# A change to a kernel

A Trainium2 kernel in Tile. Each change is traced through the code before it is run; then its result is given, and at the end why.

## The inputs

From the reference program:

~~~python
D_MODEL = 1024
BATCH = 1
SEQ = 256
DEPTH = 2
HEAD_DIM = 128
MOBA_HEADS = 4
RET_HEADS = 4
MOBA_BLOCK = 256
MOBA_TOPK = 3
MOBA_QCHUNK = 32
RET_CHUNK = 128
CONV_WIDTH = 3
PEER_HEADS = 8
PEER_NKEYS = 128
PEER_NEXPERTS = PEER_NKEYS * PEER_NKEYS
PEER_TOPK = 16
PEER_DKEY = 256
PEER_TOKCHUNK = 128
ROPE_THETA = 10000.0
EPS = 1e-6
N_EVEN = (DEPTH + 1) // 2
N_ODD = DEPTH // 2
MOBA_W = MOBA_HEADS * HEAD_DIM
RET_W = RET_HEADS * HEAD_DIM
EVEN_SPLITS = (MOBA_W, MOBA_W, MOBA_W, RET_W, RET_W, RET_W, RET_W)
EVEN_IN = sum(EVEN_SPLITS)
EVEN_OUT_IN = MOBA_W + RET_W
kernel_name = "moba_retention_shortconv_peer_hybrid"
_drawn_inputs = setup_inputs
def setup_inputs(seed: int = 0) -> dict:
    key = jax.random.key(seed)
    ks = jax.random.split(key, 16)
    f32 = jnp.float32
    nrm = lambda k, shape, sc: jax.random.normal(k, shape, f32) * sc
    return {
        "x": nrm(ks[0], (BATCH, SEQ, D_MODEL), 1.0),
        "norm_mix": 1.0 + nrm(ks[1], (DEPTH, D_MODEL), 0.02),
        "norm_ffn": 1.0 + nrm(ks[2], (DEPTH, D_MODEL), 0.02),
        "even_w_in": nrm(ks[3], (N_EVEN, D_MODEL, EVEN_IN), D_MODEL ** -0.5),
        "even_w_out": nrm(ks[4], (N_EVEN, EVEN_OUT_IN, D_MODEL), EVEN_OUT_IN ** -0.5),
        "odd_w_in": nrm(ks[5], (N_ODD, D_MODEL, 3 * D_MODEL), D_MODEL ** -0.5),
        "odd_conv": nrm(ks[6], (N_ODD, CONV_WIDTH, D_MODEL), CONV_WIDTH ** -0.5),
        "odd_w_out": nrm(ks[7], (N_ODD, D_MODEL, D_MODEL), D_MODEL ** -0.5),
        "peer_w_q": nrm(ks[8], (DEPTH, D_MODEL, PEER_HEADS * PEER_DKEY), D_MODEL ** -0.5),
        "peer_sub_keys": nrm(ks[9], (DEPTH, PEER_HEADS, 2, PEER_NKEYS, PEER_DKEY // 2), (PEER_DKEY // 2) ** -0.5),
        "peer_u": nrm(ks[10], (DEPTH, PEER_NEXPERTS, D_MODEL), D_MODEL ** -0.5),
        "peer_v": nrm(ks[11], (DEPTH, PEER_NEXPERTS, D_MODEL), 0.1),
        "final_norm": 1.0 + nrm(ks[12], (D_MODEL,), 0.02),
    }
def setup_inputs(seed=0):
    import zlib
    import numpy as np
    out = dict(_drawn_inputs(seed))
    spreads = {}
    factors = {'norm_ffn': 5.115, 'final_norm': 2.886}
    for name, (base, spread) in spreads.items():
        noise = np.random.default_rng([zlib.crc32(name.encode()), seed]).standard_normal(out[name].shape)
        drawn = base * np.exp(spread * noise) if base else spread * noise
        out[name] = __import__('jax').numpy.asarray(drawn.astype(out[name].dtype))
    for name, factor in factors.items():
        out[name] = (out[name] * factor).astype(out[name].dtype)
    return out
~~~

## The kernel

This version passes the check below. Parts that the changes do not touch are left out, as marked.

~~~python
from contextlib import ExitStack
import numpy as np
import concourse.bass as bass
import concourse.tile as tile
from concourse import mybir
from concourse._compat import with_exitstack
F32 = mybir.dt.float32
F32R = mybir.dt.float32r
BF16 = mybir.dt.bfloat16
U32 = mybir.dt.uint32
AF = mybir.ActivationFunctionType
OP = mybir.AluOpType
AX = mybir.AxisListType
PSUM = bass.MemoryType.PSUM
P = 128
S = 256
D = 1024
ND = D // P
EPS = 1e-6
HD = 128
SCALE = HD ** -0.5
NH = 4
PH = 8
NK = 128
TK = 16
NPAIR = 2 * PH
NEG = -3.0e38
WIDTHS = [TK // (a + 1) for a in range(TK)]
STARTS = [sum(WIDTHS[:a]) for a in range(TK)]
NC = sum(WIDTHS)
TG = 96
TD = S - TG
STEPS = TG
SUB = 32
RAW = 8
ROWS = 2
# ... lines 37 to 49 stand in the diff
C_ST = C_IO + P
C_DS = C_ST + TK
C_IB = C_DS + TK
C_ONE = C_IB + TK
C_N = C_ONE + 1
M_COS = 0
M_SIN = M_COS + 2 * HD
M_MASK = M_SIN + 2 * HD
M_DEC = M_MASK + 3 * P
M_N = M_DEC + NH * 3 * P
def shape_constants():
    c = np.zeros((P, C_N), np.float32)
    c[:, C_ID:C_ID + P] = np.eye(P)
    c[:, C_IO:C_IO + P] = np.arange(P)[None, :]
    c[:, C_ONE] = 1.0
    c[:, C_ST:C_ST + TK] = np.array(STARTS)[None, :]
# ... lines 66 to 75 left out
    for th in range(2):
# ... lines 77 to 92 left out
class Stream:
    SPLIT = 2
    def __init__(self, ctx, tc, srcs):
        self.nc = tc.nc
        self.srcs = srcs
        self.raw_pool = ctx.enter_context(tc.tile_pool(name="wraw", bufs=RAW))
        self.hi_pool = ctx.enter_context(tc.tile_pool(name="whi", bufs=3))
# ... lines 100 to 102 left out
        self.raw = {}
        self.part = {}
# ... lines 105 to 110 left out
        t = self.raw_pool.tile([P, D], F32, tag="raw", name=f"raw{i}")
        src = self.srcs[i]
        (self.nc.scalar if len(src) > 2 and src[2] else self.nc.sync).dma_start(t, src[0])
        self.raw[i] = t
    def whole(self, i):
        return self.srcs[i][1] is None
    def _split(self):
# ... lines 118 to 121 left out
        t = self.raw.pop(i)
        pools = self.more if i < self.end and i % 5 > 2 else (self.hi_pool, self.lo_pool)
        hi = pools[0].tile([P, D], F32R, tag="hi", name=f"hi{i}")
        lo = pools[1].tile([P, D], BF16, tag="lo", name=f"lo{i}")
        self.nc.scalar.copy(hi, t)
        eng = self.nc.gpsimd if self.srcs[i][1] else self.nc.vector
        eng.tensor_tensor(lo, t, hi.bitcast(F32), OP.subtract)
        self.part[i] = (hi, lo)
# ... lines 130 to 136 left out
    def ahead(self, extra=0):
        n = len(self.srcs)
        while True:
            if self.nl < n and self.free(self.nl - RAW):
                self._load()
            elif self.ns < min(n, self.nu + extra + self.depth()) and self.ns < self.nl:
                self._split()
            else:
                return
    def next(self, ahead=True):
        if ahead:
            self.ahead(1)
        i = self.nu
        self.nu += 1
        if self.whole(i):
            self.ns = max(self.ns, i + 1)
            return self.raw.pop(i)
        return self.part.pop(i)
@with_exitstack
def trunk_kernel(ctx, tc, x, small, cst, mcst, ew_in, ew_out, ow_in, ow_out, wq, keys, pu, pv, pun, gains, out):
# ... lines 157 to 161 left out
    pers = ctx.enter_context(tc.tile_pool(name="pers", bufs=1))
# ... lines 163 to 171 left out
    def peer_srcs(l):
        r = [(wq[l, f], f not in (1, 2)) for f in range(NPAIR)]
        r += [(pu[l, i], None) for i in range(NK) if i not in PRE]
        r += [(pv[l, i], None, i % 2 == 1) for i in range(NK)]
        return r
    srcs += peer_srcs(0)
    OF = [b * ND + k for k in range(ND) for b in (1, 2, 0)]
    srcs += [(ow_in[f], i not in (1, 2) and i % 4 != 3) for i, f in enumerate(OF)]
    srcs += [(ow_out[c], c % 2 == 0 and c < 6) for c in range(ND)]
    srcs += peer_srcs(1)
    h = pers.tile([P, 2, D], F32, tag="h", name="h")
    C = pers.tile([P, C_N], F32, tag="cst", name="cst")
    G = pers.tile([P, 7 * ND], F32, tag="small", name="small")
    KO = pers.tile([P, NPAIR * NK], F32, tag="ko", name="ko")
    ident = C[:, C_ID:C_ID + P]
    iota = C[:, C_IO:C_IO + P]
    Xb = pers.tile([P, ND, S], BF16, tag="xb", name="xb")
    XF = pers.tile([P, ND, TD], F32, tag="xf", name="xf")
    XG = pers.tile([P, 2, D], F32, tag="xg", name="xg")
    IG = pers.tile([P, 2, TG], F32, tag="ig", name="ig")
    xv = {}
    st = Stream(ctx, tc, srcs)
    def hid_tile(name):
        return ps_hid.tile([P, 512], F32, tag="hid", name=name)
    def side_tile(name):
        return ps_side.tile([P, 512], F32, tag="side", name=name)
    def acc_tile(n, name):
        return ps_acc.tile([P, 512], F32, tag=f"acc{n}", name=name)
    uid = [0]
# ... lines 201 to 225 stand in the diff
        t = slice(th * P, (th + 1) * P)
        c = slice(col * 512, (col + 1) * 512)
        return [
            lambda: pe.matmul(acc, ah[:, t], hi[:, c], start=first, stop=False),
# ... lines 230 to 236 stand in the diff
            w = st.next()
            p = part(i)
            for a in range(4):
                run(v_mm(w, p, accs[a], a // 2, a % 2, i == 0, False))
# ... lines 241 to 253 stand in the diff
        t = pool.tile([P, n], F32, tag="rs_t", name=nm("t"))
        v.tensor_scalar(ms, ssq, 1.0 / dim, EPS, op0=OP.mult, op1=OP.add)
        act.activation(t, ms, AF.Sqrt)
        v.reciprocal(y, t)
        v.tensor_tensor(t, y, y, OP.mult)
        v.tensor_tensor(t, t, ms, OP.mult)
        v.tensor_scalar(t, t, -0.5, 1.5, op0=OP.mult, op1=OP.add)
        v.tensor_tensor(y, y, t, OP.mult)
        return y
    Z = pers.tile([P, S], BF16, tag="z", name="z")
    def busy(n):
        ps = hid_tile(nm("busy"))
        for _ in range(n):
            pe.matmul(ps[:, :S], Z[:, :P], Z, start=True, stop=True)
    def new_x2():
        xv["x2"] = pers.tile([P, ND, 2, S], F32R, tag="x2", name=nm("x2"))
    class Sums:
        def __init__(self):
            self.w = pers.tile([P, 2, 8], F32, tag="nw", name=nm("nw"))
        def table(self):
            act.activation(self.w[:, 0, 6:7], C[:, C_ONE:C_ONE + 1], AF.Sqrt)
        def square(self, a, junk):
            th, ch = a // 2, a % 2
            act.activation(junk, h[:, th, ch * 512:(ch + 1) * 512], AF.Square, accum_out=self.w[:, th, ch:ch + 1])
        def col(self, th, i):
            return self.w[:, th, i:i + 1]
        def scale(self, th):
            return self.col(th, 7)
        def mean0(self, th):
            v.tensor_scalar(self.col(th, 2), self.col(th, 0), 1.0 / D, EPS, op0=OP.mult, op1=OP.add)
        def root(self, th):
            act.activation(self.col(th, 3), self.col(th, 1), AF.Sqrt, scale=1.0 / D, bias=self.col(th, 2))
        def rstd(self, th):
            w = [self.col(th, i) for i in range(8)]
            v.scalar_tensor_tensor(w[5], w[1], 1.0 / D, w[2], op0=OP.mult, op1=OP.add)
            v.reciprocal(w[4], w[3])
            v.scalar_tensor_tensor(w[6], w[4], w[5], w[4], op0=OP.mult, op1=OP.mult)
            v.tensor_scalar(w[6], w[6], -0.5, 1.5, op0=OP.mult, op1=OP.add)
            v.tensor_tensor(w[7], w[4], w[6], OP.mult)
    class Norm(Sums):
# ... lines 294 to 301 stand in the diff
            self.table()
        def turn(self, a):
            th, ch = a // 2, a % 2
            if th == 0:
                for j in range(2):
# ... lines 307 to 319 stand in the diff
                                       op0=OP.mult, op1=OP.subtract)
                if k % 2:
                    gp.tensor_copy(Xb[:, kk - 1:kk + 1, :], x2[:, kk - 1:kk + 1, 0, :].bitcast(F32))
        def done(self, a, junk):
            if a == 1:
                self.turn(0)
            if a < 3:
                self.square(a, junk)
            if a == 1:
                self.mean0(0)
                self.root(0)
            if a == 2:
# ... lines 332 to 368 stand in the diff
            x2 = xv["x2"]
            v.tensor_tensor(XF, x2[:, :, 0, TG:].bitcast(F32), x2[:, :, 1, TG:].bitcast(F32), OP.add)
            v.tensor_tensor(XF, XF, ps[:, None, TG:].to_broadcast([P, ND, TD]), OP.mult)
            v.scalar_tensor_tensor(XG[:TG, 0, :], h[:TG, 0, :], self.scale(0)[:TG], XG[:TG, 1, :],
                                   op0=OP.mult, op1=OP.mult)
            act.copy(XG[:TG, 1, :], XG[:TG, 0, :])
            for q in range(2):
                gp.dma_start(XG[TG:, q, :], XG[q * SUB:(q + 1) * SUB, 0, :])
    class Final(Sums):
        def __init__(self, xs, g):
            super().__init__()
            self.xs = xs
            self.g = g
        def warm(self):
            nc.sync.dma_start(self.g, gains[2])
            self.table()
        def gained(self, a, eng):
            th, c = a // 2, slice(a % 2 * 512, (a % 2 + 1) * 512)
            eng.tensor_tensor(self.xs[:, th, c], h[:, th, c], self.g[:, c], OP.mult)
        def done(self, a, junk):
            self.square(a, junk)
            if a < 2:
                self.gained(a, gp)
            if a % 2:
                self.mean0(a // 2)
                self.root(a // 2)
            if a == 3:
                self.rstd(0)
                self.gained(2, v)
                self.gained(3, v)
                for ch in range(2):
                    self.put(0, ch, v)
                self.rstd(1)
                for ch in range(2):
                    self.put(1, ch, act if ch else v)
        def put(self, th, ch, eng):
            c = slice(ch * 512, (ch + 1) * 512)
            x = self.xs[:, th, c]
            if eng is act:
                act.activation(x, x, AF.Copy, scale=self.scale(th))
            else:
                v.tensor_scalar(x, x, self.scale(th), None, op0=OP.mult)
# ... lines 411 to 414 left out
    class Pump:
# ... lines 416 to 420 left out
        def run(self, budget):
            self.credit = min(self.credit + budget, max(2 * budget, 3.0))
            while self.q and self.q[0][0] <= self.credit:
                c, f = self.q.pop(0)
                self.credit -= c
                if f is not None:
# ... lines 427 to 429 left out
        def flush(self):
            while self.q:
                f = self.q.pop(0)[1]
                if f is not None:
                    f()
    def split_act(c2, cb, k, src, t, alone=False):
        act.copy(c2[:, k, 0, t], src)
        if alone:
            act.copy(cb[:, k, t], src)
        v.tensor_tensor(c2[:, k, 1, t], src, c2[:, k, 0, t].bitcast(F32), OP.subtract)
        if not alone:
            gp.tensor_copy(cb[:, k, t], c2[:, k, 0, t].bitcast(F32))
    def load_keys(l):
        for c in (slice(0, 4 * NK), slice(4 * NK, NPAIR * NK)):
            gp.dma_start(KO[:, c], keys[l][:, c])
    def even_mixer(before, norm):
        with tc.tile_pool(name=nm("mix"), bufs=1) as mp, tc.tile_pool(name=nm("mix2"), bufs=2) as mp2:
            st.deep(mp2, 4 * len(GORD) + ND)
            M = mp.tile([P, M_N], F32, tag="mcst", name="mcst")
            nc.sync.dma_start(M[:, :M_MASK], mcst[:, :M_MASK])
            c2 = mp.tile([P, ND, 2, S], F32R, tag="c2", name="c2e")
            cb = mp.tile([P, ND, S], BF16, tag="cb", name="cbe")
# ... lines 452 to 454 left out
            def rope(g, gacc, th):
                def f():
                    accs = gacc[g]
                    t1 = mp2.tile([P, NH, HD], F32, tag="rt1", name=nm("rt1"))
                    t2 = mp2.tile([P, NH, HD], F32, tag="rt2", name=nm("rt2"))
                    a = accs[th].rearrange("p (h d) -> p h d", h=NH)
# ... lines 461 to 463 left out
                    r = before.scale(th)
                    def times(o, x, y, n):
                        v.scalar_tensor_tensor(o, x, r, y[:, None, :].to_broadcast([P, NH, n]),
# ... lines 467 to 474 left out
            def rope_tr(g, th):
                def f():
                    src = roped.pop((g, th))
                    ps = side_tile(nm("rtr"))
                    for hh in range(NH):
                        pe.transpose(ps[:, hh * P:(hh + 1) * P], src[:, hh, :], ident)
# ... lines 481 to 483 left out
            def moba_scores(hh):
                def f():
# ... lines 486 to 492 left out
                    rg_ = [slice(0, P), slice(P, 3 * P)]
# ... lines 494 to 496 left out
                    for th in range(2):
                        act.activation(sb[:, rg_[th]], sb[:, rg_[th]], AF.Exp, bias=w[:, 2 + th:3 + th], scale=SCALE,
# ... lines 499 to 504 left out
            def moba_tr(hh):
                def f():
                    sb = probs.pop(hh)
                    ps = side_tile(nm("mt"))
                    for b in range(3):
                        pe.transpose(ps[:, b * P:(b + 1) * P], sb[:, b * P:(b + 1) * P], ident)
# ... lines 511 to 514 left out
            def moba_av(hh):
                def f():
                    t = pT[hh]
                    c = slice(hh * HD, (hh + 1) * HD)
# ... lines 519 to 522 left out
                    split_act(c2, cb, hh, ps[:, :S], slice(0, S))
# ... lines 524 to 537 left out
            def ret_av(hh):
                def f():
                    t = rT[hh]
                    c = slice(hh * HD, (hh + 1) * HD)
# ... lines 542 to 551 left out
            def ret_norm():
                r = rsqrt_of(mp, rss.rearrange("p a h -> p (a h)"), 2 * NH, HD)
                for th in range(2):
                    for hh in range(NH):
                        c = slice(hh * HD, (hh + 1) * HD)
                        v.scalar_tensor_tensor(ro[:, th, c], ro[:, th, c], r[:, th * NH + hh:th * NH + hh + 1],
                                               nat[6][:, th, c], op0=OP.mult, op1=OP.mult)
            def ret_tr(hh):
                def f():
                    ps = side_tile(nm("rt"))
                    for th in range(2):
                        pe.transpose(ps[:, th * P:(th + 1) * P], ro[:, th, hh * HD:(hh + 1) * HD], ident)
                    split_act(c2, cb, NH + hh, ps[:, :S], slice(0, S), True)
                return f
            def evac(g, gacc, fn):
                def f():
                    for th in range(2):
                        if th == 0 and g == 2:
                            v.tensor_scalar(nat[g][:, th, :], gacc[g][th], before.scale(th), None, op0=OP.mult)
                        else:
                            act.activation(nat[g][:, th, :], gacc[g][th], fn, scale=before.scale(th))
# ... lines 573 to 605 left out
            for n, g in enumerate(GORD):
                gacc[g] = accs = [acc_tile((1 - n % 2) * 2 + th, nm("ea")) for th in range(2)]
                for q in range(4):
                    w = st.next()
                    todo = []
                    for d in range(2):
                        p = (xv["x2"][:, 2 * q + d, 0, :], xv["x2"][:, 2 * q + d, 1, :], Xb[:, 2 * q + d, :])
                        todo += [v_mm(w, p, accs[th], th, d, q + d == 0, q + d == 4) for th in range(2)]
                    if n + q == 0:
                        for m in range(3):
                            run([t[m] for t in todo])
                    else:
                        for t in todo:
                            run(t)
                    run(steps[n * 4 + q])
            late = {0: [ret_norm], 3: [ret_tr(0), ret_tr(1)], 4: [ret_tr(2)], 5: [ret_tr(3)]}
            def each(i):
                if i == 2:
                    norm.warm()
                run(late.get(i, []))
# ... lines 626 to 659 stand in the diff
                split_act(c2, cb, k, z, slice(0, S))
# ... lines 661 to 667 stand in the diff
            few = pool.tile([P, ROWS, D], F32, tag="grow", name=nm("grow"))
            self.rows = [few[:, i, :] for i in range(ROWS)]
            self.acc = [pool.tile([P, D], F32, tag=f"gacc{q}", name=nm("gacc")) for q in range(3)]
            self.hid = pool.tile([P, STEPS], F32, tag="ghid", name=nm("ghid"))
            self.known = 0
            self.rate = 0.0
# ... lines 674 to 679 stand in the diff
        def row(self, s_):
            return self.rows[s_] if s_ < ROWS else self.rows[s_ % (ROWS + MORE)]
        def issue(self):
            while (self.i < self.TOTAL and (self.i < self.known or self.known == STEPS)
                   and self.i < self.c + len(self.rows)):
                s_ = self.i
                self.i += 1
                table = pun if s_ < STEPS else pv.rearrange("l i p d -> (l i p) d")
                gp.indirect_dma_start(self.row(s_), None, table,
                                      bass.IndirectOffsetOnAxis(IG[:, 0, s_ % STEPS:s_ % STEPS + 1].bitcast(U32), 0))
        def consume(self):
            s_ = self.c
            r = self.row(s_)
            j = s_ % STEPS
            q = j // SUB
            w = self.hid[:, j:j + 1]
            if s_ < STEPS:
                v.scalar_tensor_tensor(r, r, 1.0, XG[:, q % 2, :], op0=OP.mult, op1=OP.mult, accum_out=w)
# ... lines 698 to 706 stand in the diff
                v.scalar_tensor_tensor(self.acc[q][:TG], r[:TG], w[:TG], self.acc[q - 1][:TG], op0=OP.mult, op1=OP.add)
                v.tensor_scalar(self.acc[q][TG:], r[TG:], w[TG:], None, op0=OP.mult)
                self.part(q - 1)
            else:
# ... lines 711 to 716 stand in the diff
                v.tensor_tensor(h[:TG, 0, :], self.acc[a][:TG], h[:TG, 0, :], OP.add)
        def part(self, q):
            gp.dma_start(self.acc[0][q * SUB:(q + 1) * SUB, :], self.acc[q][TG:, :])
        def step(self):
            self.credit += self.rate
            while self.credit >= 1.0 and self.c < self.i:
                self.credit -= 1.0
                self.consume()
                self.issue()
            self.credit = min(self.credit, 3.0)
    def peer(l, before, norm):
        with tc.tile_pool(name=nm("hg"), bufs=1) as hp:
            HG = hp.tile([P, NK, TD], F32, tag="hg", name=nm("hg"))
            flat = HG.rearrange("p i t -> p (i t)")
            off = [SCR]
            def scr(n):
                o = off[0]
                off[0] += n
                assert off[0] <= NK * TD
                return flat[:, o:o + n]
            skT = KO
            qT = [scr(S) for _ in range(2)]
            hk = NPAIR // 2 * NK
            SC = [[None, scr(hk)] for _ in range(2)]
            first_late = off[0] // TD
            for s_ in SC:
                s_[0] = scr(hk)
            m1, m2 = SC[0][0], SC[1][0]
            def sc(th, f):
                o = f % PH * NK
                return SC[th][f // PH][:, o:o + NK]
            V = [scr(NPAIR * TK) for _ in range(2)]
            IU = [scr(NPAIR * TK) for _ in range(2)]
            IF = [scr(NPAIR * TK) for _ in range(2)]
            cand = [scr(PH * NC) for _ in range(2)]
            dI = [scr(PH * TK) for _ in range(2)]
            top = scr(2 * PH * TK)
            PU = [scr(PH * TK) for _ in range(2)]
            PF = [scr(PH * TK) for _ in range(2)]
            r1 = [scr(PH * TK) for _ in range(2)]
            r2 = [scr(PH * TK) for _ in range(2)]
# ... lines 758 to 760 left out
            ga = Gather(hp)
            def slot_of(i):
                k = PRE[i]
                return ga.acc[k - 11] if k >= 11 else flat[:, k * D:(k + 1) * D]
# ... lines 765 to 770 left out
            def top16(todo):
                for val, _, s_ in todo:
                    v.max(val[:, :8], s_)
                for val, idx, s_ in todo:
                    v.max_index(idx[:, :8].bitcast(U32), val[:, :8], s_)
                for val, _, s_ in todo:
                    v.match_replace(s_, in_to_replace=val[:, :8], in_values=s_, imm_value=NEG)
                for val, _, s_ in todo:
                    v.max(val[:, 8:], s_)
                for val, idx, s_ in todo:
                    v.max_index(idx[:, 8:].bitcast(U32), val[:, 8:], s_)
            def scores(f):
                ps = side_tile(nm("sc"))
                for th in range(2):
                    pe.matmul(ps[:, th * NK:(th + 1) * NK], qT[f % 2][:, th * P:(th + 1) * P],
                              skT[:, f * NK:(f + 1) * NK], start=True, stop=True)
                for th in range(2):
                    act.activation(sc(th, f), ps[:, th * NK:(th + 1) * NK], AF.Copy, scale=before.scale(th))
# ... lines 789 to 794 left out
            def stage2_build(th, hf):
                def g():
                    hs = slice(hf * HH, (hf + 1) * HH)
# ... lines 798 to 801 left out
                    for a in range(TK // 2):
                        w = WIDTHS[a]
                        v.tensor_tensor(cc[:, :, STARTS[a]:STARTS[a] + w],
                                        vv[:, :, 0, a:a + 1].to_broadcast([P, HH, w]), vv[:, :, 1, 0:w], OP.add)
                    mid = TK // 2
                    v.tensor_tensor(cc[:, :, STARTS[mid]:], vv[:, :, 0, mid:],
                                    vv[:, :, 1, 0:1].to_broadcast([P, HH, mid]), OP.add)
# ... lines 809 to 819 left out
            def c4(o):
                return C[:, None, None, o:o + TK].to_broadcast(n4)
            M1 = m1.rearrange("p (h k a) -> p h k a", h=HH, k=TK)
            M2 = m2.rearrange("p (h k a) -> p h k a", h=HH, k=TK)
            def extract(th, hf):
                hs = slice(hf * HH, (hf + 1) * HH)
# ... lines 826 to 829 left out
                def f0():
# ... lines 831 to 833 left out
                    v.scalar_tensor_tensor(dd, dd, CODE, C[:, None, C_DS:C_DS + TK].to_broadcast([P, HH, TK]),
# ... lines 835 to 841 left out
                return [
                    (0.7, f0),
                    (1.2, lambda: v.tensor_tensor(M1, pf[:, :, :, None].to_broadcast(n4), c4(C_ST), OP.is_ge)),
                    (1.2, lambda: v.tensor_tensor(M2, M1, dd[:, :, None, :].to_broadcast(n4), OP.mult)),
                    (1.2, lambda: v.tensor_reduce(of(r1[th]), M2, axis=AX.X, op=OP.add)),
                    (0.7, f1),
                    (1.2, lambda: v.tensor_tensor(M1, b3[:, :, :, None].to_broadcast(n4), c4(C_IB), OP.is_equal)),
                    (1.2, lambda: v.tensor_tensor(M2, M1, ii[:, :, 1:2, :].to_broadcast(n4), OP.mult)),
                    (1.2, lambda: v.tensor_reduce(of(r2[th]), M2, axis=AX.X, op=OP.add)),
                ]
            def gates(th):
# ... lines 853 to 855 left out
                v.tensor_tensor(g3, t3, t3[:, :, 0:1].to_broadcast([P, PH, TK]), OP.subtract)
# ... lines 857 to 859 left out
            def gates_norm(th):
# ... lines 861 to 865 left out
                v.tensor_tensor(g3, g3, s1[:, :, None].to_broadcast([P, PH, TK]), OP.mult)
            def spread(w, src, hf):
                if hf == 0:
                    for q in range(3):
                        gp.dma_start(IG[TG:, w, q * SUB:(q + 1) * SUB], src[q * SUB:(q + 1) * SUB, :SUB])
                    v.tensor_copy(IG[:TG, w, :SUB], src[:TG, SUB:2 * SUB])
                else:
                    v.tensor_copy(IG[:TG, w, SUB:], src[:TG, 2 * SUB:])
            def places(hf):
                c = slice(hf * 2 * SUB, (hf + 1) * 2 * SUB)
                v.tensor_scalar(ex[:TG, 0, c], r1[0][:TG, c], float(NK), float(l * NK * NK), op0=OP.mult, op1=OP.add)
                v.tensor_tensor(ex[:TG, 1, c].bitcast(U32), ex[:TG, 0, c], r2[0][:TG, c], OP.add)
                spread(0, ex[:, 1, :], hf)
                ga.known = STEPS if hf else SUB
                ga.issue()
            def shares():
                for hf in range(2):
                    spread(1, gw[:, :PH * TK], hf)
            def idx_tr():
                ps = [side_tile(nm("it")) for _ in range(2)]
                for th in range(2):
                    n = PH * TK
                    for j, src in enumerate((r1[th], r2[th], gw[:, th * n:(th + 1) * n])):
                        pe.transpose(ps[th][:, j * P:(j + 1) * P], src, ident)
                    t = slice(0, P - TG) if th == 0 else slice(P - TG, TD)
                    src = ps[th][:, :3 * P].rearrange("p (j t) -> p j t", j=3)[:, :, TG if th == 0 else 0:]
                    act.copy(idxT[:, :3, t], src)
                    act.activation(idxT[:, 3, t], src[:, 2, :], AF.Copy, scale=-1.0)
            def chain(th, hf):
                pump.add((1.0, stage2_build(th, hf)))
# ... lines 896 to 904 stand in the diff
                    pump.add((1.35, stage1(0, f - 1, f)))
                    if f <= HH * 2:
                        pump.add((1.35, stage1(1, f - 1, f)))
                    if f == HH * 2:
                        chain(0, 0)
                        pump.add((0.6, lambda: places(0)))
                    if early:
                        i = early.pop(0)
                        nc.sync.dma_start(slot_of(i), pu[l, i])
                pump.run(3.2)
            ga.widen()
            ga.issue()
            def after_first():
                scores(NPAIR - 1)
                pump.add((1.35, stage1(0, NPAIR - 1, NPAIR)))
                chain(0, 1)
# ... lines 921 to 929 left out
            def onehots(g):
                A, B = KO.rearrange("p (n t i) -> p n t i", t=GT, i=P)[:, g % 2 * 2:g % 2 * 2 + 2].rearrange(
                    "p n t i -> n p t i")
                for j in range(GT):
                    t = g * GT + j
                    act.activation(B[:, j], iota, AF.Abs, bias=idxT[:, 1, t:t + 1], scale=-1.0)
                for j in range(GT):
                    t = g * GT + j
                    act.activation(B[:, j], B[:, j], AF.Relu, bias=idxT[:, 2, t:t + 1], scale=idxT[:, 3, t:t + 1])
                v.tensor_tensor(A, iota[:, None, :].to_broadcast([P, GT, P]),
                                idxT[:, 0, g * GT:(g + 1) * GT][:, :, None].to_broadcast([P, GT, P]), OP.is_equal)
                ohs[g] = (A, B)
            def g_mm(g):
                A, B = ohs.pop(g)
                ps = acc_tile(2 + g % 2, nm("G")) if g % 4 < 2 else side_tile(nm("G"))
# ... lines 945 to 947 left out
            def g_put(g, ps, n):
                t = slice(g * GT, (g + 1) * GT)
                src = ps.rearrange("p (t i) -> p i t", t=GT)
                if n < NK:
# ... lines 952 to 954 left out
            gst = {"g": -1, "credit": 0.0, "rate": 0.0}
            def slot(n):
                g = gst["g"]
                if g < 0 or g >= NG:
                    return
                gst["credit"] += gst["rate"]
                if gst["credit"] < 1.0:
                    return
                gst["credit"] -= 1.0
# ... lines 964 to 967 left out
                gst["g"] = g + 1
            def dense_u(i):
                w = slot_of(i) if i in PRE else st.next()
                ps = acc_tile(i % 4, nm("hid")) if i % 4 < 2 else hid_tile(nm("hid"))
                for k in range(ND):
                    pe.matmul(ps[:, :TD], w[:, k * P:(k + 1) * P], XF[:, k, :], start=k == 0, stop=k == ND - 1)
                    if k == ND // 2 - 1:
# ... lines 975 to 977 left out
            def weight_parts(j, low=True):
                raw = st.raw[first + j]
                whi[j] = st.hi_pool.tile([P, D], F32R, tag="hi", name=nm("vhi"))
# ... lines 981 to 983 left out
            def weight_rest(j):
                raw = st.raw[first + j]
                wlo[j] = st.lo_pool.tile([P, D], BF16, tag="lo", name=nm("vlo"))
                v.tensor_tensor(wlo[j], raw, whi[j].bitcast(F32), OP.subtract)
            first = st.nu + NK - len(PRE)
            for i in range(NK):
# ... lines 990 to 992 left out
                if i == NK - 1:
                    gst["rate"] = 1.0
                    while gst["g"] < NG:
                        slot(i)
                T = max(gst["g"], 0) * GT
                if T < TD:
                    act.activation(HG[:, i, T:], ps[:, T:TD], AF.Gelu)
                if T > 0:
                    act.activation(ps[:, :T], ps[:, :T], AF.Gelu)
                    v.tensor_tensor(HG[:, i, :T], ps[:, :T], HG[:, i, :T], OP.mult)
                slot(i + 1)
                if gst["g"] < 0:
                    if i == first_late - 2:
                        pump.flush()
                    if pump.q:
                        pump.run(1.4)
                    else:
                        gst["g"] = 0
# ... lines 1011 to 1017 stand in the diff
                    weight_parts(i - NK + QUIET + 1)
            upool.close()
            vpool = ExitStack()
            vp = vpool.enter_context(tc.tile_pool(name=nm("vp"), bufs=3))
            OT = XG.rearrange("p q d -> p (q d)")[:, :ND * S].rearrange("p (b t) -> p b t", b=ND)
            assert ga.c >= STEPS
            ga.rate = (ga.TOTAL - ga.c) / (NK - 14.0)
            vo = [acc_tile(b, nm("vo")) for b in range(4)]
            vo += [side_tile(nm("vo")) for _ in range(2)] + [hid_tile(nm("vo")) for _ in range(2)]
            def row_parts(j):
                hsb[j] = hs, hb = [vp.tile([P, 2, TD], F32R, tag="hs", name=nm("hs")),
                                   vp.tile([P, TD], BF16, tag="hb", name=nm("hb"))]
                act.copy(hs[:, 0, :], HG[:, j, :])
                act.copy(hb, HG[:, j, :])
            def row_rest(j):
                hs = hsb[j][0]
# ... lines 1034 to 1037 left out
            for i in range(NK):
# ... lines 1039 to 1045 left out
                if i == NK - 8:
                    norm.warm()
                w = st.next()
                m = dict(start=i == 0, skip_group_check=True)
                if i not in SPL:
                    for b in range(ND):
                        pe.matmul(vo[b][:, :TD], w[:, b * P:(b + 1) * P], HG[:, i, :], stop=False, **m)
                else:
                    hi, lo, (hs, hb) = whi.pop(i), wlo.pop(i), hsb.pop(i)
                    for b in range(ND):
                        pe.matmul(vo[b][:, :2 * TD], hi[:, b * P:(b + 1) * P], hs, stop=i == NK - 1, **m)
                    for b in range(ND):
                        pe.matmul(vo[b][:, :TD], lo[:, b * P:(b + 1) * P], hb, stop=i == NK - 1, **m)
                if i > 1:
                    ga.step()
                if i == 3:
                    v.memset(OT[:, :, :TG], 0.0)
            while ga.c < ga.TOTAL:
                ga.consume()
            ga.fold()
            for b in range(ND):
                act.copy(OT[:, b, TG:], vo[b][:, TD:2 * TD])
                v.tensor_tensor(OT[:, b, TG:], vo[b][:, :TD], OT[:, b, TG:], OP.add)
            fq = [acc_tile(a, nm("fq")) for a in range(4)]
            for a in range(4):
                th, ch = a // 2, a % 2
                for b in range(4):
                    pe.transpose(fq[a][:, b * P:(b + 1) * P], OT[:, ch * 4 + b, th * P:(th + 1) * P], ident)
                c = slice(ch * 512, (ch + 1) * 512)
                v.tensor_tensor(h[:, th, c], fq[a], h[:, th, c], OP.add)
                norm.done(a, fq[a])
            vpool.close()
    with tc.manual_schedule():
        norms = [Norm(0)]
        nc.sync.dma_start(G, small)
        nc.sync.dma_start(C[:, :P], cst[:, :P])
        for th in range(2):
            (nc.scalar if th else nc.sync).dma_start(h[:, th, :], x[th])
        nc.sync.dma_start(C[:, P:], cst[:, P:])
        v.memset(Z, 0.0)
        act.activation(norms[0].w[:, 0, 6:7], Z[:, 0:1], AF.Sqrt)
# ... lines 1087 to 1093 stand in the diff
        peer(0, a, b)
        a = Norm(3)
        odd_mixer(b, a)
        peer(1, a, Final(KO.rearrange("p (a d) -> p a d", a=2), XF.rearrange("p k t -> p (k t)")[:, :D]))
def kernel(**inputs):
    import concourse.bacc as bacc
    from concourse.bass_utils import run_bass_kernel_spmd
    a = {n: np.asarray(t) for n, t in inputs.items()}
    def ct(t):
        return np.ascontiguousarray(t)
    c, m = shape_constants()
    gains = np.stack([a["norm_mix"][0], a["norm_ffn"][0], a["norm_mix"][1], a["norm_ffn"][1], a["final_norm"]])
    conv = a["odd_conv"][0].reshape(3, ND, P).transpose(2, 1, 0).reshape(P, 3 * ND)
    small = np.concatenate([conv] + [gains[i].reshape(ND, P).T for i in range(4)], axis=1)
    arrays = {
        "x": ct(a["x"].reshape(2, P, D)),
# ... lines 1110 to 1113 left out
        "ew_out": ct(a["even_w_out"][0].reshape(ND, P, D)),
        "ow_in": ct(a["odd_w_in"][0].reshape(ND, P, 3 * ND, P).transpose(2, 1, 0, 3)).reshape(3 * ND, P, D),
        "ow_out": ct(a["odd_w_out"][0].reshape(ND, P, D)),
        "wq": ct(a["peer_w_q"].reshape(2, ND, P, NPAIR, P).transpose(0, 3, 2, 1, 4)).reshape(2, NPAIR, P, D),
        "keys": ct(a["peer_sub_keys"].reshape(2, NPAIR, NK, P).transpose(0, 3, 1, 2)).reshape(2, P, NPAIR * NK),
        "pu": ct(a["peer_u"].reshape(2, NK, P, ND, P).transpose(0, 1, 4, 3, 2)).reshape(2, NK, P, D),
        "pv": ct(a["peer_v"].reshape(2, NK, P, D)),
        "pun": ct(a["peer_u"].reshape(2 * NK * P, D)),
# ... lines 1122 to 1130 left out
~~~

## The check

Each version is built for the chip and then run in the instruction-level simulator with its race detector on. The run must end, and the outputs must be finite and agree with the reference within bounds. A version can fail by a data race, a semaphore race, a deadlock, NaN or inf, wrong values, a read of memory that it has not written, or a refusal by the build. The simulator fills memory that was never written with NaN and refuses most reads of bytes that still belong to an earlier tile. Tile gives a tile its slot at its first write; tiles of one tag take their slots in the order in which the code first writes them, while other ready work may be reordered; a deadlock over slots is found when the kernel is built. The race detector takes semaphore waits and drains, with what follows from them, as order. Queue order serves between TensorE's matmuls and transposes, except in the row-tile case below; on another engine it does not order a compute instruction's write after an earlier compute instruction's read, whatever the distance. It also counts as data races, when nothing orders them, two engines on one PSUM bank and 32-partition quadrant, reads included; two matmuls from different row tiles of one tiling mode into one bank and quadrant; and two Pool instructions in which different Q7 cores both read or both write the same 16 partitions, the cores being counted from each operand's start partition. A wait on an engine's compute instruction covers its earlier compute instructions. Most reads of SBUF or PSUM bytes last written under another tensor's name are refused, padding included.

## Change 1, to the kernel above

~~~diff
--- before.py
+++ after.py
@@ -37,13 +37,14 @@
 MORE = 4
 GT = 4
 SCR = 11 * D
-UPTO = 134
+UPTO = 126
 SPL = [i for i in range(NK) if i % 2 or i % 8 == 4]
 CODE = 64.0
 WHOLE = 1.5 * 2.0 ** 23
 PRE = {5 * k: k for k in range(11)} | {70: 11, 85: 12, 100: 13}
 AHEAD = 3
 QUIET = 4
+CALM = 11
 NG = TD // GT
 C_ID = 0
 C_IO = C_ID + P
@@ -201,25 +202,33 @@
     def nm(s):
         uid[0] += 1
         return f"{s}{uid[0]}"
-    def u_tile(A2, Ab, mid=None, first=False, ps=None):
+    def u_tile(A2, Ab, ps=None):
         hi, lo = st.next()
         if ps is None:
             ps = hid_tile(nm("hid"))
         def one(k, s_):
             pe.matmul(ps[:, :S], hi[:, k * P:(k + 1) * P], A2[:, k, s_, :], start=k == 0 and s_ == 0, stop=False)
-        if first:
-            for s_ in range(2):
-                for k in range(ND):
-                    one(k, s_)
-        else:
-            for k in range(ND):
-                one(k, 0)
-                one(k, 1)
-        if mid is not None:
-            mid()
+        for k in range(ND):
+            one(k, 0)
+            one(k, 1)
         for k in range(ND):
             pe.matmul(ps[:, :S], lo[:, k * P:(k + 1) * P], Ab[:, k, :], start=False, stop=k == ND - 1)
         return ps
+    def u_pair(A2, Ab, tail):
+        ws = [st.next(ahead=False) for _ in range(2)]
+        pss = [hid_tile(nm("hid")) for _ in range(2)]
+        for k in range(ND):
+            for s_ in range(2):
+                for (hi, lo), ps in zip(ws, pss):
+                    pe.matmul(ps[:, :S], hi[:, k * P:(k + 1) * P], A2[:, k, s_, :], start=k == 0 and s_ == 0,
+                              stop=False)
+            if k == 0:
+                tail()
+                st.ahead(0)
+        for (hi, lo), ps in zip(ws, pss):
+            for k in range(ND):
+                pe.matmul(ps[:, :S], lo[:, k * P:(k + 1) * P], Ab[:, k, :], start=False, stop=k == ND - 1)
+        return pss
     def v_mm(w, part, acc, th, col, first, last):
         hi, lo = w
         ah, al, ab = part
@@ -230,7 +239,7 @@
             lambda: pe.matmul(acc, al[:, t], hi[:, c], start=False, stop=False),
             lambda: pe.matmul(acc, ab[:, t], lo[:, c], start=False, stop=last),
         ]
-    def v_phase(n, part, each, done):
+    def v_phase(n, part, each, norm):
         accs = [acc_tile(i, nm("acc")) for i in range(4)]
         for i in range(n - 2):
             each(i)
@@ -241,13 +250,16 @@
         each(n - 2)
         each(n - 1)
         ws = [st.next(), st.next(ahead=False)]
+        st.ahead(0)
         ps = [part(n - 2), part(n - 1)]
         for a in range(4):
             for j in range(2):
                 run(v_mm(ws[j], ps[j], accs[a], a // 2, a % 2, False, j == 1))
+                if a == 3 and j == 0:
+                    norm.amid()
             v.tensor_tensor(h[:, a // 2, (a % 2) * 512:(a % 2 + 1) * 512], accs[a],
                             h[:, a // 2, (a % 2) * 512:(a % 2 + 1) * 512], OP.add)
-            done(a, accs[a])
+            norm.done(a, accs[a])
     def rsqrt_of(pool, ssq, n, dim):
         ms = pool.tile([P, n], F32, tag="rs_ms", name=nm("ms"))
         y = pool.tile([P, n], F32, tag="rs_y", name=nm("y"))
@@ -294,8 +306,8 @@
         def __init__(self, gi):
             super().__init__()
             self.gi = gi
-            self.wb = pers.tile([P, 2, P], F32, tag="nwb", name=nm("nwb"))
             self.ps = {}
+            self.turned = False
         def warm(self):
             if self.gi in (1, 3):
                 nc.sync.dma_start(XG[:, 1, :], gains[self.gi // 2])
@@ -307,13 +319,13 @@
                     self.ps[ch, j] = acc_tile(j, nm("xt")) if ch else side_tile(nm("xt"))
             for k in range(4):
                 kk = ch * 4 + k
-                o = (k % 2 * 2 + th) * P
-                pe.transpose(self.ps[ch, k // 2][:, o:o + P], h[:, th, kk * P:(kk + 1) * P], ident)
-        def parts(self, ch):
+                o = (k // 2 * 2 + th) * P
+                pe.transpose(self.ps[ch, k % 2][:, o:o + P], h[:, th, kk * P:(kk + 1) * P], ident)
+        def parts(self, ch, ks=range(4)):
             x2 = xv["x2"]
-            for k in range(4):
+            for k in ks:
                 kk = ch * 4 + k
-                ps = self.ps[ch, k // 2][:, k % 2 * S:(k % 2 + 1) * S]
+                ps = self.ps[ch, k % 2][:, k // 2 * S:(k // 2 + 1) * S]
                 gain = G[:, (3 + self.gi) * ND + kk:(3 + self.gi) * ND + kk + 1]
                 act.activation(x2[:, kk, 0, :], ps, AF.Copy, scale=gain)
                 v.scalar_tensor_tensor(x2[:, kk, 1, :], ps, gain, x2[:, kk, 0, :].bitcast(F32),
@@ -332,37 +344,41 @@
                 self.turn(1)
                 self.rstd(0)
                 self.mean0(1)
+                new_x2()
             if a == 3:
-                new_x2()
-                self.turn(2)
+                if not self.turned:
+                    self.turn(2)
                 self.parts(0)
-                self.turn(3)
-                self.square(a, junk)
-                self.parts(1)
-                self.root(1)
-                st.ahead(0)
-                self.rstd(1)
+                self.junk = junk
+        def amid(self):
+            self.turn(2)
+            self.turned = True
+        def tail(self):
+            self.turn(3)
+            self.parts(1)
+            self.square(3, self.junk)
+            self.root(1)
+            self.rstd(1)
         def first(self, junk):
             new_x2()
             for a in (0, 2, 1, 3):
                 self.turn(a)
-            self.parts(0)
+            self.parts(0, (0,))
             st._split()
+            self.parts(0, (1, 2, 3))
             st._split()
             self.parts(1)
+            st.ahead(0)
             for a in range(4):
                 self.square(a, junk)
             for th in range(2):
                 self.mean0(th)
                 self.root(th)
                 self.rstd(th)
-            st.ahead(0)
         def spread(self):
-            for th in range(2):
-                v.tensor_scalar(self.wb[:, th], ident, 0.0, self.scale(th), op0=OP.mult, op1=OP.add)
             ps = side_tile(nm("rb"))
             for th in range(2):
-                pe.matmul(ps[:, th * P:(th + 1) * P], self.wb[:, th], ident, start=True, stop=True)
+                pe.matmul(ps[:, th * P:(th + 1) * P], self.scale(th).to_broadcast([P, P]), ident, start=True, stop=True)
             return ps[:, :S]
         def rows(self):
             ps = self.spread()
@@ -626,34 +642,37 @@
             def part(i):
                 c = EC[i]
                 return c2[:, c, 0, :], c2[:, c, 1, :], cb[:, c, :]
-            v_phase(ND, part, each, norm.done)
+            v_phase(ND, part, each, norm)
     def odd_mixer(before, norm):
         with tc.tile_pool(name=nm("mix"), bufs=1) as mp, tc.tile_pool(name=nm("mix2"), bufs=2) as mp2:
             c2 = mp.tile([P, ND, 2, S], F32R, tag="c2", name="c2o")
             cb = mp.tile([P, ND, S], BF16, tag="cb", name="cbo")
             st.deep(mp2, 4 * ND)
             rs = mp.tile([P, 2, S], F32, tag="rs", name="rs")
-            us = [acc_tile(i, nm("u"))[:, :S + 2] for i in range(2)]
-            for u in us:
-                v.memset(u[:, 0:2], 0.0)
+            us = []
             for k in range(ND):
-                u = us[k % 2]
                 w = [G[:, k * 3 + j:k * 3 + j + 1] for j in range(3)]
-                ps = u_tile(xv["x2"], Xb, first=k == 0)
                 if k == 0:
+                    ps, pt = u_pair(xv["x2"], Xb, before.tail)
                     rb = before.spread()
                     act.copy(rs[:, 0], rb)
                     v.tensor_tensor(rs[:, 1], rb, rs[:, 0], OP.mult)
                     load_keys(1)
+                    us = [acc_tile(i, nm("u"))[:, :S + 2] for i in range(2)]
+                    for u in us:
+                        v.memset(u[:, 0:2], 0.0)
+                else:
+                    ps = u_tile(xv["x2"], Xb)
+                u = us[k % 2]
                 cg = mp2.tile([P, S], F32, tag="cg", name=nm("cg"))
                 v.tensor_tensor(cg, ps[:, :S], rs[:, 1], OP.mult)
-                ps = u_tile(xv["x2"], Xb)
+                ps = u_tile(xv["x2"], Xb) if k else pt
                 v.tensor_tensor(u[:, 2:], ps[:, :S], cg, OP.mult)
                 y = mp2.tile([P, S], F32, tag="y", name=nm("y"))
                 v.tensor_scalar(y, u[:, 0:S], w[0], None, op0=OP.mult)
                 v.scalar_tensor_tensor(y, u[:, 1:S + 1], w[1], y, op0=OP.mult, op1=OP.add)
                 v.scalar_tensor_tensor(y, u[:, 2:S + 2], w[2], y, op0=OP.mult, op1=OP.add)
-                ps = u_tile(xv["x2"], Xb)
+                ps = u_tile(xv["x2"], Xb, None if k else acc_tile(2, nm("hid")))
                 z = mp2.tile([P, S], F32, tag="z", name=nm("z"))
                 v.tensor_tensor(z, ps[:, :S], y, OP.mult)
                 v.tensor_tensor(z, z, rs[:, 0], OP.mult)
@@ -661,7 +680,7 @@
             def each(i):
                 if i == 2:
                     norm.warm()
-            v_phase(ND, lambda c: (c2[:, c, 0, :], c2[:, c, 1, :], cb[:, c, :]), each, norm.done)
+            v_phase(ND, lambda c: (c2[:, c, 0, :], c2[:, c, 1, :], cb[:, c, :]), each, norm)
     class Gather:
         TOTAL = 2 * STEPS
         def __init__(self, pool):
@@ -674,6 +693,7 @@
             self.i = 0
             self.c = 0
             self.credit = 0.0
+            self.later = {}
         def widen(self):
             t = pers.tile([P, MORE, D], F32, tag="x2", name=nm("rows"))
             self.rows += [t[:, i, :] for i in range(MORE)]
@@ -698,9 +718,10 @@
                 if s_ == SUB - 1:
                     gp.dma_start(XG[TG:, 0, :], XG[2 * SUB:TG, 0, :])
                 if j % SUB == SUB - 1:
-                    c = slice(q * SUB, (q + 1) * SUB)
-                    act.activation(self.hid[:, c], self.hid[:, c], AF.Gelu)
-                    v.tensor_tensor(self.hid[:, c], self.hid[:, c], IG[:, 1, c], OP.mult)
+                    w = self.hid[:, q * SUB:(q + 1) * SUB]
+                    g = IG[:, 1, q * SUB:(q + 1) * SUB]
+                    self.later[s_ + 2] = lambda: act.activation(w, w, AF.Gelu)
+                    self.later[s_ + 4] = lambda: v.tensor_tensor(w, w, g, OP.mult)
             elif j == 0:
                 v.tensor_scalar(self.acc[0], r, w, None, op0=OP.mult)
             elif j % SUB == 0:
@@ -711,6 +732,7 @@
                 v.scalar_tensor_tensor(self.acc[q], r, w, self.acc[q], op0=OP.mult, op1=OP.add)
             if s_ == self.TOTAL - 1:
                 self.part(2)
+            self.later.pop(s_, lambda: None)()
             self.c += 1
         def fold(self):
             for a in (2, 0):
@@ -896,9 +918,11 @@
                 pump.add(*[(2.2, stage2_top(th, a, a + 2)) for a in range(hf * HH, (hf + 1) * HH, 2)])
                 pump.add(*extract(th, hf))
             for f in range(NPAIR):
-                ps = u_tile(xv["x2"], Xb, first=f == 0)
+                if f == 0:
+                    pair = u_pair(xv["x2"], Xb, before.tail)
+                ps = pair[f] if f < 2 else u_tile(xv["x2"], Xb)
                 act.copy(qT[f % 2], ps[:, :S])
-                if f == 0:
+                if f == 1:
                     before.rows()
                 if f:
                     scores(f - 1)
@@ -1011,7 +1035,7 @@
                         gst["rate"] = NG / (2.0 * (NK - 8 - i))
                         onehots(0)
                         onehots(1)
-                ga.rate = 0.85 if gst["g"] < 0 else max(1.0, (UPTO - ga.c) / max(NK - QUIET - i, 1))
+                ga.rate = 0.85 if gst["g"] < 0 else (UPTO - ga.c) / (NK - CALM - i) if i < NK - CALM else 0.6
                 if i < NK - QUIET:
                     ga.step()
                 elif i in (NK - QUIET, NK - QUIET + 2):
@@ -1087,7 +1111,7 @@
         for _ in range(3):
             st._load()
         busy(24)
-        norms[0].first(acc_tile(3, nm("junk")))
+        norms[0].first(hid_tile(nm("junk")))
         a = Norm(1)
         even_mixer(norms[0], a)
         b = Norm(2)
~~~

### Trace

1. Hunks in order.
- Constants: `UPTO` 134 to 126, new `CALM = 11`.
- `u_tile` loses `mid` and `first`. `u_pair` takes two stream entries, two `hid` banks and a `tail` callback.
- `v_phase` takes `norm`, adds `st.ahead(0)` after the last two `next` calls, and calls `norm.amid()` inside a = 3.
- `Norm`: `nwb` is gone and `turned` is new. Transposes go to tile `k % 2`, half `k // 2`. placeholder `first` is reordered. `spread` uses a broadcast stationary operand.
- `odd_mixer`: `us` is allocated after the pair, and the third tile of k = 0 sits in acc2.
- `Gather`: Gelu and the product are deferred through `later`.
- `peer`: pair for f = 0, 1; `rows` at f == 1; a new rate formula. Junk of `first` is a hid tile.

2. `u_pair` arithmetic. For k = 0..7 and s_ = 0, 1 each of two `ps` gets `hi_k * A2[k, s_]`, with start only at k = 0, s_ = 0, and then eight lo matmuls with stop at k = 7. That is the same set of 24 products as `u_tile`. The two groups lie in separate `hid` tiles, and two live tiles never share a bank, so neither start flag clears the other's written-bits.

3. PSUM slots. `vo` holds four acc, two side and two hid tiles at once, which makes eight banks, so two live `hid` tiles fit. In `peer`, `pair[0]` is read by `act.copy` at f = 0 and `pair[1]` at f = 1. The next `hid_tile` is first written at f = 2, after the release of `pair[0]`. In `odd_mixer`, `ps` is read by `cg` and `pt` by `u[:, 2:]` before k = 1 takes a hid tile. The third tile uses acc2, whose earlier owner `fq[2]` is last touched by `square(2, junk)`.

4. Does the interrupted norm still have its banks? `turn(0)` makes two side tiles and `turn(1)` makes acc0 and acc1 at a = 2. `turn(2)` and `turn(3)` have th = 1 and only write the second halves. For k = 3, ch = 1, the transposes land in acc tile 1 at offsets 256 and 384. `parts` reads tile `k % 2 = 1`, columns 256:512, so writer and reader agree. `self.junk` is acc3 and is written again in `tail`. In `odd_mixer` no acc3 is asked for before that, and `us` (acc0, acc1) now come after `tail`. The printed part of `peer` also asks for none; lines 758–760 and 765–770 are left out.

5. Does `tail` come before every use of what it makes? At k = 0 the matmuls read `x2[:, 0]`, from `parts(0)`. `tail` then runs `turn(3)`, `parts(1)` (x2 chunks 4–7 and Xb), `square(3)`, `root(1)` and `rstd(1)`. Chunks 4–7 are read at k = 4 and later, Xb only in the lo loop. `scale(1)` is first read in `spread` or `scores(0)`, both after the pair. `root(1)` needs column 2, written by `mean0(1)` at a = 2 after `square(2)`. `Final` has no `tail` or `amid`, but it only goes to the second `peer`, which calls just `warm` and `done`. Norm(1), Norm(2) and Norm(3) each reach a consumer that calls `before.tail`.

6. `amid`: at a = 3, j = 0 `turn(2)` transposes `h[:, 1, 0:512]`, which the add of a = 2 completed. It writes side banks while acc3 stays open. `turned` stops a repeat. `peer` calls `done` without `amid`, and there `done(3)` runs `turn(2)` itself.

7. Stream supply, the hard place: `u_pair` pops with `ahead=False`, and `done(3)` lost its `st.ahead(0)`. Are both entries split? `depth()` is left out; `SPLIT = 2` suggests 2. After the even `v_phase`, with seven groups in `GORD`, nu = 36. The new `ahead(0)` splits while ns < 36 + 2, after which 36 and 37 are both split. At the end of `peer(0)` the last `st.next()` has nu = 293, and `ahead(1)` reaches 293 + 1 + 2 = 296, so 294 and 295 are split there. Supply holds for depth 2.

8. Could the early split in `v_phase` deadlock? ACT's hi copy would block if no slot were free, while `turn(1)` on PE needs `square(0)` from ACT before the a = 3 matmuls release `ws`. Count slots: 34 % 5 = 4 goes to `more`, 35 % 5 = 0 to `hi_pool`, and 36 and 37 are at or past `end`, so also `hi_pool`. Three entries in three slots, the earlier owners 30, 31 and 32 being already consumed. For odd, 324 % 5 = 4 and 325 % 5 = 0 give the same picture with 326 and 327. No slot of `ws` is awaited at depth 2. A larger depth at that point would wait; the printed lines do not show one.

9. The second `ahead(0)`, inside `u_pair` at nu = 38: 36 and 37 are live, 38 takes the third slot, and 39 waits for the hi matmuls of 36. Those need only x2 from `tail`, whose ACT and Vector work was emitted before the split. The lo half of 39 waits for the lo matmuls, which need Xb copies that Pool received earlier. In odd, 297 waits likewise on 294. The waits run one way.

10. `spread`: lhsT is `scale(th)` broadcast along the free dimension, K = 128, M = 128. The result is the sum over k of scale[k] · I[k, n] = scale[n], in every row, as with the old `wb`. Partitions still come from dim 0 and the step is 0 in the free dimension. The Trainium skill's tensor engine page allows column steps from -1023 to 1024 for fast weight load, which fp32 does not use anyway; it lists no contiguity rule for the stationary operand. The `nw` slot passes to the next norm in `warm`, after these reads.

11. `later`: the closure variables `w` and `g` belong to one `consume` call and are not rebound afterwards. At s_ = 31 the Gelu runs at 33 and the product at 35. At 63 they run at 65 and 67, at 95 at 97 and 99. First uses of the weights are s_ = 96, 128 and 160. All come later than 35, 67 and 99. The product reads `IG[:, 1]` later than before, so `shares` is no nearer.

12. Rates: for i < 117 the divisor `117 - i` is at least 1. The target is 126, and afterwards 0.6 per step for about seven steps gives roughly 130. `assert ga.c >= STEPS` needs 96. The V loop then takes about 62 rows over 114, and the `while` after it finishes any remainder.

13. `new_x2` moved to a = 2 only names the tile; its first write is in `parts(0)`, after old readers. `first`: parts 0, then 1–3, keeps the Xb copy after both chunks. Junk in a hid tile follows `busy`, and ACT alone writes it. `rows` at f == 1 still precedes `widen`, which reuses the x2 tag.

14. Weighing: no certain fault was met. The riskiest access is the pair popped with `ahead=False`, closed by `st.ahead(0)` in `v_phase` and by `ahead(1)` in the last V trip. What remains is the unseen `depth()`, with a slot deadlock as the likeliest miss. The forecast is a pass.

Verdict before the run: it passes the check (chance of passing: 77 in 100).

### Result

The version passed the check. It also gave the right result on a Trainium2 chip.

## Why change 1 passed

A near version deadlocked:

~~~text
DeadlockException: Deadlock detected!
Tile hi297_8082 (needed by I-8084, InstTensorCopy from kernel.py::127) is waiting for a slot of tag 'hi' of pool 'whi' (bufs=3); all of that tag's slots are held by hi294_7944, hi295_7958, hi296_8076.
Tile raw305_8086 (needed by I-8087, InstDMACopy from kernel.py::114) is waiting for a slot of tag 'raw' of pool 'wraw' (bufs=8); all of that tag's slots are held by raw297_7903, raw298_7924, raw299_7942, raw300_7956, raw301_8070, raw302_8072, raw303_8074, raw304_8080.
If the tiles on a line above must be live at the same time, raise bufs= for their tag or give some of them another tag.
  line 1149, in kernel: with tile.TileContext(nc) as tc:
~~~

From that version to this one:

~~~diff
--- before.py
+++ after.py
@@ -216,5 +216,5 @@
         return ps
     def u_pair(A2, Ab, tail):
-        ws = [st.next(), st.next(ahead=False)]
+        ws = [st.next(ahead=False) for _ in range(2)]
         pss = [hid_tile(nm("hid")) for _ in range(2)]
         for k in range(ND):
@@ -225,4 +225,5 @@
             if k == 0:
                 tail()
+                st.ahead(0)
         for (hi, lo), ps in zip(ws, pss):
             for k in range(ND):
@@ -250,4 +251,5 @@
         each(n - 1)
         ws = [st.next(), st.next(ahead=False)]
+        st.ahead(0)
         ps = [part(n - 2), part(n - 1)]
         for a in range(4):
~~~

The easiest place to break is the ACT queue around the first pair of tiles in `odd_mixer`. `u_pair` emits its k = 0 matmuls, then `tail()`, then the rest. Its matmuls from k = 4 on read `x2` chunks that `parts(1)` writes inside `tail`, through `act.activation`.

The near version opened with `ws = [st.next(), st.next(ahead=False)]`. That first `next` ran `ahead(1)` before `tail` was emitted and put the `act.copy` into hi297 on ACT. The message shows `whi` full with hi294, hi295 and hi296, so the copy had to wait for a slot, in all likelihood hi294's. The matmuls that free hi294 wait for `tail`'s ACT work, queued behind that copy. The raw305 line follows: raw297 is held until hi297 is split.

Here `ws = [st.next(ahead=False) for _ in range(2)]` splits nothing, and `st.ahead(0)` stands after `tail()`. The hi297 copy may still wait, but nothing the matmuls of 294 need is behind it. The `st.ahead(0)` in `v_phase` keeps the later `peer` pairs supplied, since they pop without splitting.

The rule, from the message and the code: on a queue kept in the written order, as by `tc.manual_schedule()` here, a copy waiting for a slot must not precede work its release needs. The Trainium skill's tensor engine page gives ScalarE a strict FIFO queue.

The trace in hindsight. The forecast was right. Step 9 decided it: the split's `ahead(0)` comes after the ACT and Vector work of `tail`, so 297 waits on 294 and "The waits run one way". Step 7 had 294 and 295 split before `odd_mixer`, which agrees with their being held in the message.

One detail of step 7 is false: it has 294 and 295 both split in the last V trip. At its own depth of 2, the `next` one trip earlier, at nu = 292, already reaches 295 and splits 294, and the message's ids (hi294_7944, then raw300_7956 and hi295_7958) agree with that. The supply is the same.

Step 7's `SPLIT = 2` "suggests 2" was a guess at left-out `depth()`. In the near version hi296 and hi297 were asked for with close ids (8076 and 8082, with raw304_8080 between), as from one `ahead(1)` at nu = 294, so the limit there was at least 298 and the depth at least 3. Step 9's lo slots rest on left-out lines too. The pass settles that no slot deadlock remains at the real depth.

To carry over. When a prefetch is moved near work that is emitted in two parts, under `tc.manual_schedule()`, check on its engine's in-order queue whether the prefetch copy can wait for a slot whose release needs instructions emitted after it on that queue.
